# A change to a kernel

A Trainium2 kernel in Tile. Each change is traced through the code before it is run; then its result is given, and at the end why.

## The inputs

From the reference program:

~~~python
D_MODEL = 1024
BATCH = 1
SEQ = 256
DEPTH = 1
FOX_HEADS = 8
FOX_HEAD_DIM = 64
FOX_WIDTH = FOX_HEADS * FOX_HEAD_DIM
RET_HEADS = 4
RET_HEAD_DIM = 128
RET_WIDTH = RET_HEADS * RET_HEAD_DIM
MIX_WIDTH = FOX_WIDTH + RET_WIDTH
D_FF = 4 * D_MODEL
Q_BLOCK = 128
RET_CHUNK = 128
ROPE_BASE = 10000.0
EPS = 1e-6
N_MOD = 6
IN_COLS = 4 * FOX_WIDTH + FOX_HEADS + 4 * RET_WIDTH
DEPTH_2 = 2
NSA_HEADS = 8
NSA_KV_GROUPS = 2
NSA_HPG = NSA_HEADS // NSA_KV_GROUPS
NSA_HEAD_DIM = 64
NSA_WIDTH = NSA_HEADS * NSA_HEAD_DIM
NSA_KV_WIDTH = NSA_KV_GROUPS * NSA_HEAD_DIM
NSA_N_KV = 6
CMP_BLOCK = 32
CMP_STRIDE = 16
SEL_BLOCK = 64
SEL_TOP_N = 16
WINDOW = 512
NSA_QBLOCK = 64
POOL_WINDOWS = (2, 4, 8, 16)
POOL_GROUPS = len(POOL_WINDOWS)
POOL_WIDTH = D_MODEL - NSA_WIDTH
POOL_GROUP_DIM = POOL_WIDTH // POOL_GROUPS
A_IN = NSA_WIDTH + NSA_N_KV * NSA_KV_WIDTH + 3 * NSA_HEADS + POOL_WIDTH
GLA_HEADS = 4
GLA_KEY_WIDTH = D_MODEL // 2
GLA_VAL_WIDTH = D_MODEL
GLA_GATE_RANK = 16
def setup_inputs(seed=0):
    out = dict(first_inputs(seed))
    for name, value in second_inputs(seed + 1).items():
        if name != "x":
            out[name + "_2"] = value
    return out
def setup_inputs(seed=0):
    import zlib
    import numpy as np
    out = dict(_drawn_inputs(seed))
    spreads = {}
    factors = {'q_norm_gain': 8.0,
     'k_norm_gain': 8.0,
     'fox_out_gain': 8.0,
     'ret_out_gain': 7.239,
     'a_cmp_pos_2': 7.672,
     'a_cmp_b1_2': 54.69,
     'c_gate_b_2': 5.543}
    for name, (base, spread) in spreads.items():
        noise = np.random.default_rng([zlib.crc32(name.encode()), seed]).standard_normal(out[name].shape)
        drawn = base * np.exp(spread * noise) if base else spread * noise
        out[name] = __import__('jax').numpy.asarray(drawn.astype(out[name].dtype))
    for name, factor in factors.items():
        out[name] = (out[name] * factor).astype(out[name].dtype)
    return out
~~~

## The kernel

This version passes the check below. Parts that the changes do not touch are left out, as marked.

~~~python
# ... lines 1 to 4 stand in the diff
import concourse.tile as tile
from concourse import mybir
from concourse._compat import with_exitstack
F32 = mybir.dt.float32
F32R = mybir.dt.float32r
BF16 = mybir.dt.bfloat16
U8 = mybir.dt.uint8
AF = mybir.ActivationFunctionType
ALU = mybir.AluOpType
AX = mybir.AxisListType
PSUM = bass.MemoryType.PSUM
P = 128
D = 1024
KT = 8
ALPHA = 4 ** 0.25
EPS = 1e-6
# ... lines 21 to 38 stand in the diff
V_END = V_B1 + 2
@with_exitstack
def net(ctx: ExitStack, tc: tile.TileContext, a: dict, out: bass.AP):
    nc = tc.nc
    nc.scalar.preload_act_table_set("natural_log_exp_and_others")
    one = ctx.enter_context(tc.tile_pool(name="one", bufs=1))
    wp = ctx.enter_context(tc.tile_pool(name="wp", bufs=1))
    sp = ctx.enter_context(tc.tile_pool(name="sp", bufs=1))
    ps = ctx.enter_context(tc.tile_pool(name="ps", bufs=1, space=PSUM))
    uid = [0]
    def nm(s):
# ... lines 50 to 57 stand in the diff
        def close(self):
            self.guard.__exit__(None, None, None)
    def sm(n, s="sm", p=P):
        return sp.tile([P, 32], F32, tag="sm", bufs=24, name=nm(s))[:p, :n]
    def yt(s="y"):
        return sp.tile([P, 1024], F32, tag="y", bufs=2, name=nm(s))
    def natt(s="nat"):
        return sp.tile([P, 1024], F32, tag="nat", bufs=2, name=nm(s))
    def h32t():
        return sp.tile([P, 512], F32, tag="h32", bufs=2, name=nm("h32"))
    def xt(s="x"):
        return sp.tile([P, 1024], F32, tag="x", bufs=2, name=nm(s))
    def actT(s):
        return sp.tile([P, KT, 256], F32R, tag="actT", bufs=4, name=nm(s))
    def bank(tag):
        return lambda s="b": ps.tile([P, 512], F32, tag=tag, bufs=2, name=nm(s))
    bankA, bankO, bankL, bankT = (bank(t) for t in "AOLT")
    V, S, G, T = nc.vector, nc.scalar, nc.gpsimd, nc.tensor
    def tt(o, x, y, op, e=None):
        (e or V).tensor_tensor(o, x, y, op=op)
    def mm(o, l, r, start, stop):
        T.matmul(o, l, r, start=start, stop=stop)
    def mm3(o, lhs, rhs, start, stop):
        (lh, ll), (rh, rl) = lhs, rhs
        mm(o, lh, rl, start, False)
        mm(o, ll, rh, False, False)
        mm(o, lh, rh, False, stop)
    cst = one.tile([P, C_END], F32, name="cst")
    vec = one.tile([P, V_END], F32, name="vec")
    xs = [xt("x0"), xt("x1")]
    nc.sync.dma_start(vec, a["vec"])
    for t in range(2):
        nc.sync.dma_start(xs[t], a["x"][t * P:(t + 1) * P, :])
    nc.sync.dma_start(cst[:, :C_BTRI], a["cst"][:, :C_BTRI])
    ident = cst[:, C_ID:C_ID + P]
    tri = cst[:, C_TRI:C_TRI + P]
    ones = cst[:, C_ONE:C_ONE + P]
    identb = one.tile([P, P], BF16, name="identb")
    maskb = one.tile([P, P], BF16, name="maskb")
    glam = one.tile([P, P], U8, name="glam")
    def load(src, n):
# ... lines 99 to 106 stand in the diff
        return hi, lo
    def split(raw, n, e=None):
        hi, lo = wtile(n)
        S.copy(hi, raw)
        tt(lo, raw, hi.bitcast(F32), ALU.subtract, e)
        return hi, lo
    def rstd(v, n):
        y = sm(n, "rs")
        w = sm(n, "rw")
        S.activation(w, v, AF.Ln)
        S.activation(y, w, AF.Exp, scale=-0.5)
        if n == 1:
            V.tensor_scalar(w, y, y, v, op0=ALU.mult, op1=ALU.mult)
        else:
            tt(w, y, y, ALU.mult)
            tt(w, w, v, ALU.mult)
        V.tensor_scalar(w, w, -0.5, 1.5, op0=ALU.mult, op1=ALU.add)
        r = sm(n, "rr")
        tt(r, y, w, ALU.mult)
        return r
    def bc(v, n):
        return v.unsqueeze(2).to_broadcast([v.shape[0], v.shape[1], n])
    def g3(x, k):
        return x.rearrange("p (k n) -> p k n", k=k)
    def transposes(src, n=4):
        pt = bankT()
        for i in range(n):
            T.transpose(pt[:, i * P:(i + 1) * P], src[:, i * P:(i + 1) * P], ident)
        return pt
    def split_T(src, t, hi, lo, g=None, b=None, k0=0, nk=8):
        for h in range(nk // 4):
            pt = g3(transposes(src[:, h * 512:(h + 1) * 512]), 4)
            ks = slice(k0 + 4 * h, k0 + 4 * h + 4)
            ho, lo_ = hi[:, ks, t * P:(t + 1) * P], lo[:, ks, t * P:(t + 1) * P]
            if g is None:
                S.copy(ho, pt)
                tt(lo_, pt, ho.bitcast(F32), ALU.subtract)
                continue
            h32 = g3(h32t(), 4)
            tt(h32, pt, bc(g[:, ks], P), ALU.mult)
            if b is not None:
                tt(h32, h32, bc(b[:, ks], P), ALU.add)
            S.copy(ho, h32)
            tt(lo_, h32, ho.bitcast(F32), ALU.subtract)
    def pair(hi, lo, k, t):
        return hi[:, k, t * P:(t + 1) * P], lo[:, k, t * P:(t + 1) * P]
# ... lines 153 to 162 stand in the diff
    def proj_ts(h, us, t, bank=bankA):
        acc = bank("pj")
        for k in range(KT):
            mm3(acc[:, :us.ncol], pair(*h, k, t), us.get(k), k == 0, k == KT - 1)
        return acc
    def proj_ws(h, src, idx, bank=bankA):
        acc = bank("pw")
        for j in range(2):
            hi, lo = unit(src[idx + j, :, :1024], 1024)
            hi, lo = g3(hi, KT), g3(lo, KT)
            o = acc[:, j * 256:(j + 1) * 256]
            for k in range(KT):
                mm(o, hi[:, k], h[1][:, k], k == 0, False)
                mm(o, lo[:, k], h[0][:, k], False, False)
                mm(o, hi[:, k], h[0][:, k], False, k == KT - 1)
        return g3(acc, 2)
    cs = one.tile([P, 8], F32, name="cs")
    e8 = sm(8)
    S.activation(e8, vec[:, V_C:V_C + 8], AF.Exp, scale=-1.0)
    V.tensor_scalar(e8, e8, 1.0, None, op0=ALU.add)
# ... lines 183 to 193 stand in the diff
        S.activation(junk, x, AF.Square, accum_out=ss)
        v = sm(1)
        V.tensor_scalar(v, ss, 1.0 / D, EPS, op0=ALU.mult, op1=ALU.add)
        return rstd(v, 1)
    p0 = Scratch("p0")
    hA = (actT("hAh"), actT("hAl"))
# ... lines 200 to 202 left out
    ffp = bankT("ffp")
    def ada_load(kb):
        raws[kb] = [p0("ra0", 1024, 6) for _ in range(2)]
# ... lines 206 to 211 left out
    def weights(kb):
        e = G if kb < KT - 1 else V
        ws = wts[kb] = []
        for raw, n in zip(wraw.pop(kb), (1024, 512)):
            hi, lo = wtile(n)
            S.copy(hi, raw)
            for c in range(0, n, 512):
                cs_ = slice(c, c + 512)
# ... lines 220 to 229 left out
    def modulate(kb):
        accA = ada.pop(kb)
        pm = bankT("pm")
        for j in range(2):
            mm(pm[:, j:j + 1], accA[:, j * P:(j + 1) * P], ones[:, 0:1], True, True)
        for j in range(2):
            S.activation(modc[:, j * 8 + kb:j * 8 + kb + 1], pm[:, j:j + 1], AF.Identity,
                         bias=modb[:, j * 8 + kb:j * 8 + kb + 1])
# ... lines 238 to 244 left out
    def project(kb):
        cols = wts.pop(kb)
# ... lines 247 to 264 left out
    with tc.manual_schedule():
        rs = [rms_scale(xs[t], t) for t in range(2)]
        xn = [p0("xn", 1024, 2) for _ in range(2)]
# ... lines 268 to 281 left out
        for kb in range(KT):
# ... lines 283 to 292 left out
            if kb + 2 < KT:
                ada_fma(kb + 2)
            if kb + 1 < KT:
                low(kb + 1)
            if kb + 2 < KT:
                weights(kb + 2)
    nc.sync.dma_start(cst[:, C_BTRI:], a["cst"][:, C_BTRI:])
    G.tensor_copy(identb, ident)
    G.tensor_copy(maskb, cst[:, C_MASK:C_MASK + P])
    G.tensor_copy(glam, cst[:, C_GLA:C_GLA + P])
    p0.close()
# ... lines 304 to 310 stand in the diff
                V.tensor_scalar(acc, raw, c, None, op0=ALU.mult)
            else:
# ... lines 313 to 332 stand in the diff
    gq = one.tile([P, 1], F32, name="gq")
    V.tensor_scalar(gq[0:64], vec[0:64, V_GQ:V_GQ + 1], 0.125, None, op0=ALU.mult)
    V.tensor_scalar(gq[64:66], vec[64:66, V_GQ:V_GQ + 1], 1.0, None, op0=ALU.mult)
    logf, fqT, fkT, fv = {}, {}, {}, {}
    def fox_in(t):
        fft = p1("fft", P, 1, p=8)
        V.tensor_copy(fft, ffp[0:8, t * P:(t + 1) * P])
        res = p1("aug", 1056, 2).rearrange("p (j h n) -> p j h n", j=2, h=8)
        for j in range(2):
            V.memset(res[:, j, :, 64 + j], 1.0)
            S.copy(res[:, j, :, 0:64], g3(accs[t, j], 8))
        fv[t] = p1("fv", 512, 2)
# ... lines 345 to 351 left out
        S.activation(w, w, AF.Exp, scale=-1.0)
        S.activation(w, w, AF.Ln, bias=1.0)
        lf = one.tile([P, 8], F32, name=f"logf{t}")
        V.scalar_tensor_tensor(lf, z, 0.0, w, op0=ALU.min, op1=ALU.subtract)
        logf[t] = lf
        ss = sm(16)
# ... lines 358 to 375 left out
        for j, (d, g) in enumerate(((fqT, gq), (fkT, vec[:, V_GK:V_GK + 1]))):
            d[t] = p1("fT", 1024, 4)
            for h in range(2):
                pt = bankT("fpt")
# ... lines 380 to 385 left out
        S.activation(o, src, AF.Exp, scale=-1.0)
        S.activation(o, o, AF.Ln, bias=1.0)
        S.activation(o, o, AF.Exp, scale=-1.0)
        return o
    def fox_core(t):
        nk = t + 1
# ... lines 392 to 394 left out
        for b in range(8 // hb):
# ... lines 396 to 405 left out
            for i in range(hb):
                h = b * hb + i
                S.activation(g3(p, hb)[:, i], g3(lg, hb)[:, i], AF.Exp, bias=nmx[:, i:i + 1],
                             accum_out=rs[:, h:h + 1])
            pt = transposes(p)
# ... lines 411 to 422 left out
        ss = sm(8)
        V.tensor_reduce(ss, g3(sq, 8), axis=AX.X, op=ALU.add)
# ... lines 425 to 440 left out
    def ret_rope(t, j, acc):
# ... lines 442 to 450 left out
        pt = transposes(o)
        rT[t, j] = p1("rT", 512, 4)
        S.copy(rT[t, j], pt)
    def ret_core(t):
        sts = []
        sbs = p1("aug", 1056, 2)
        for m in range(t + 1):
            st = bankL("st")
            for h in range(4):
                hs = slice(h * P, (h + 1) * P)
# ... lines 461 to 465 left out
        for h in range(4):
            hs = slice(h * P, (h + 1) * P)
# ... lines 468 to 470 left out
    def head_rms(o, nh, inv, eps, sq, ro):
        S.activation(sq, o, AF.Square)
        ss = sm(nh)
        V.tensor_reduce(ss, g3(sq, nh), axis=AX.X, op=ALU.add)
        V.tensor_scalar(ss, ss, inv, eps, op0=ALU.mult, op1=ALU.add)
        r = rstd(ss, nh)
        tt(g3(ro, nh), g3(o, nh), bc(r, 512 // nh), ALU.mult)
        return ro
    def ret_out(t, ro, rg):
        s = sigmoid(rg, p1("sig", 512, 1))
        tt(s, s, rg, ALU.mult)
        tt(ro, ro, s, ALU.mult)
        split_T(ro, t, *mixed, g=gmix, k0=4, nk=4)
    for t in range(2):
        fox_in(t)
    grp = [Units(a["w_in_b"], 4 * i, 512, 2) for i in range(5)]
    for k in (0, 2):
# ... lines 488 to 494 stand in the diff
    fo[0] = fox_core(0)
    for j in range(2):
        for t in range(2):
            ret_rope(t, j, proj_ts(hA, grp[j], t))
    fo[1] = fox_core(1)
    for t in range(2):
        acc = proj_ts(hA, grp[2], t)
        rv[t] = p1("rv", 512, 2)
        S.copy(rv[t], acc)
    for t in range(2):
        ro[t] = ret_core(t)
    for t in range(2):
        fox_out(t, fo[t], proj_ts(hA, grp[3], t, bankL))
    for t in range(2):
        ret_out(t, ro[t], proj_ts(hA, grp[4], t, bankL))
    class OutProj:
        def __init__(self, src, m):
            self.src, self.m, self.us, self.acc, self.n = src, m, {}, {}, {}
        def part(self, t, ks):
            if t not in self.acc:
                self.acc[t] = [(bankA, bankO)[t]("wo") for _ in range(2)]
                self.n[t] = 0
            for k in ks:
                if k not in self.us:
                    self.us[k] = unit(self.src[k], 1024)
                hi, lo = self.us[k]
                self.n[t] += 1
                for c in range(2):
# ... lines 523 to 531 stand in the diff
            r = pm("relu", 512, 2)[:, :src.shape[1]]
# ... lines 533 to 550 stand in the diff
            r = relu2(u, acc.rearrange("p a n -> p (a n)"))
            uT[p] = (pm("uh", 512, 5, F32R), pm("ul", 512, 5, F32R))
            S.activation(uT[p][0], r, AF.Square)
# ... lines 554 to 618 stand in the diff
            x = natt()
# ... lines 620 to 667 stand in the diff
    cw2 = one.tile([64, P], F32, name="cw2")
    nc.sync.dma_start(cw2, a["cmp_w2"])
    acc = proj_ws(hC, a["a_in_ws"], 0)
    stk = p2("stk", 1024, 1).rearrange("p (k g n) -> p k g n", k=2, g=2)
    for g in range(2):
        src = acc[64 * g:64 * g + 64]
        S.copy(stk[0:64, :, g, :], src)
        V.tensor_copy(stk[64:128, :, g, 0:255], src[:, :, 1:256])
    acc = proj_ws(hC, a["a_in_ws"], 2)
    kTg = [p2("kTg", 512, 2) for _ in range(2)]
    for g in range(2):
        (S.copy if g == 0 else V.tensor_copy)(kTg[g][0:64], acc[64 * g:64 * g + 64].rearrange("p a n -> p (a n)"))
    qTn = [p2("qTn", 1024, 2) for _ in range(2)]
    for b in range(2):
        acc = proj_ws(hC, a["a_in_ws"], 4 + 2 * b)
        for t in range(2):
            for par in range(2):
                src = acc[64 * par:64 * par + 64, :, t * P:(t + 1) * P]
                dst = qTn[t][0:64].rearrange("p (h n) -> p h n", h=8)[:, 4 * b + par:4 * b + par + 3:2]
# ... lines 687 to 691 left out
    for j in range(2):
        for g in range(2):
            s0 = stk[:, j, g, :]
            src = bass.AP(s0.tensor, s0.offset, [s0.ap[0], [2, 16], [16, 15]])
# ... lines 696 to 706 left out
    V.tensor_scalar(hw, hw, 0.044715, 1.0, op0=ALU.mult, op1=ALU.add)
    tt(hw, hw, hx, ALU.mult)
    S.activation(hw, hw, AF.Exp, scale=-2.0 * math.sqrt(2.0 / math.pi))
    V.tensor_scalar(hw, hw, 1.0, None, op0=ALU.add)
# ... lines 711 to 720 left out
    def nsa_core(t):
        nk = t + 1
# ... lines 723 to 731 left out
        V.tensor_reduce(mx, w3, axis=AX.X, op=ALU.max)
# ... lines 733 to 736 left out
        V.tensor_reduce(fc, w3, axis=AX.X, op=ALU.add)
# ... lines 738 to 742 left out
        for b in range(2):
            pt = bankT("pct")
# ... lines 745 to 747 left out
        for g in range(2):
# ... lines 749 to 754 left out
            for i in range(0, 4, 2 // nk):
                hs = list(range(i, i + 2 // nk))
# ... lines 757 to 763 left out
                mm(md, identb, maskb[:, None, :].to_broadcast([P, 2 * len(hs), P]), False, True)
                nm_ = sm(4)
                nb = 2 * len(hs)
                V.tensor_reduce(nm_[:, :nb], g3(lg, nb), axis=AX.X, op=ALU.max, negate=True)
                p = p2("np", 512, 2)
                rs = sm(4)
                for q in range(nb):
                    S.activation(g3(p, nb)[:, q], g3(lg, nb)[:, q], AF.Exp, bias=nm_[:, q:q + 1],
                                 accum_out=rs[:, q:q + 1])
                f = sm(4)
                V.reciprocal(f[:, :nb], rs[:, :nb])
                h0 = 4 * g + i
                tt(f[:, :nb].rearrange("p (h b) -> p h b", b=2), f[:, :nb].rearrange("p (h b) -> p h b", b=2),
# ... lines 777 to 786 stand in the diff
                        (S.copy if (br + k) % 2 else V.tensor_copy)(dst, pt[:, :, br, k])
            for br in range(2):
                for k in range(nk):
                    for par in range(2):
                        rhs = g3(pTs[br][k], 4)[:, par:par + 3:2]
                        mm(oP[par], vkv[k][:, br * P + g * 64:br * P + g * 64 + 64], rhs, False, br == 1 and k == t)
            ho, lo = (m[:, 2 * g:2 * g + 2, t * P:(t + 1) * P] for m in mixB)
            src = g3(o[:, 0:256], 2)
# ... lines 795 to 802 stand in the diff
    pw = p2("pw", 512, 1)
    nc.sync.dma_start(pw, a["pool_w"])
    for g in range(4):
        gs = slice(g * P, (g + 1) * P)
        pr = bankA("pr")
        mm(pr[:, 0:P], un[0][:, gs], poA[:, g * 256:g * 256 + P], True, True)
        mm(pr[:, P:256], un[0][:, gs], poA[:, g * 256 + P:g * 256 + 256], True, False)
        mm(pr[:, P:256], un[1][:, gs], poB[:, gs], False, True)
        rT_ = p2("prT", 256, 2)
        V.tensor_copy(rT_, pr[:, :256])
        py = bankA("py")
        mm(py[:, :256], pw[:, gs], rT_, True, True)
        sc_ = vec[:, V_PSC + g:V_PSC + g + 1]
        S.activation(mixB[0][:, 4 + g], py[:, :256], AF.Identity, scale=sc_)
        V.scalar_tensor_tensor(mixB[1][:, 4 + g], py[:, :256], sc_, mixB[0][:, 4 + g].bitcast(F32),
                               op0=ALU.mult, op1=ALU.subtract)
    op = OutProj(a["a_out"], mixB)
# ... lines 820 to 848 stand in the diff
        z = bankO("gz")
        mm(z, aT, gw2[0:17], True, True)
        w = p3("loga", 512, 2)
        S.activation(w, z, AF.Abs)
        S.activation(w, w, AF.Exp, scale=-1.0)
        S.activation(w, w, AF.Ln, bias=1.0)
        V.scalar_tensor_tensor(w, z, 0.0, w, op0=ALU.min, op1=ALU.subtract)
        loga[t] = w
        pb = bankL("gb")
        for h in range(4):
            hs = slice(h * P, (h + 1) * P)
            mm(pb[:, hs], w[:, hs], cst[:, C_BTRI:C_BTRI + P], True, True)
        E[t], Ei[t] = p3("E", 512, 2), p3("Ei", 512, 2)
        S.activation(E[t], pb, AF.Exp)
        S.activation(Ei[t], pb, AF.Exp, scale=-1.0)
        bl_ = sm(4)
        V.tensor_copy(bl_, g3(pb, 4)[:, :, 63])
        kuE[t] = p3("kuE", 256, 2)
# ... lines 867 to 882 stand in the diff
    kT0 = p3("kT0", 512, 1)
    for b in range(2):
        acc = proj_ws(hE, a["c_in_k"], 2 * b)
        for t in range(2):
            src = acc[:, :, t * P:(t + 1) * P]
            hs = slice(2 * b, 2 * b + 2)
            tt(g3(ktT[t], 4)[:, hs], src, g3(Ei[t], 4)[:, hs], ALU.mult)
            tt(g3(kuT[t], 4)[:, hs], src[:, :, 0:64], g3(kuE[t], 4)[:, hs], ALU.mult)
        S.copy(g3(kT0, 4)[:, 2 * b:2 * b + 2], acc[:, :, 0:P])
    sf = bankL("sf")
    mm(sf, cst[:, C_SUF:C_SUF + P], loga[0], True, True)
    sfe = p3("sfe", 512, 1)
    S.activation(sfe, sf, AF.Exp)
    ks = p3("ks", 512, 1)
# ... lines 897 to 904 left out
    for b in range(2):
        acc = proj_ws(hE, a["c_in_q"], 2 * b)
        for t in range(2):
            hs = slice(2 * b, 2 * b + 2)
# ... lines 909 to 911 left out
    def gla_core(t):
        pa = bankL("att")
        po = bankT("off")
        for h in range(4):
            hs = slice(h * P, (h + 1) * P)
# ... lines 917 to 919 left out
        at = p3("at", 512, 2)
# ... lines 921 to 929 left out
        for b in range(2):
            o = bankO("go")
            for i in range(2):
                h = 2 * b + i
                os_ = slice(i * 256, (i + 1) * 256)
                mm(o[:, os_], at[:, h * P:(h + 1) * P], vt[t][:, h * 256:(h + 1) * 256], True, t == 0)
                if t == 1:
                    mm(o[:, os_], qx[:, h * P:(h + 1) * P], state[:, h * 256:(h + 1) * 256], False, True)
            res.append(head_rms(o, 2, 1.0 / 256, LN_EPS, p3("sq", 512, 2), p3("go", 512, 4)))
# ... lines 939 to 941 left out
    ru = [Units(a["c_in_r"], 4 * i, 512, 2) for i in range(2)]
    for b in range(2):
        for t in range(2):
            acc = proj_ts(hE, ru[b], t)
            s = sigmoid(acc, p3("gs", 512, 2))
            tt(s, s, acc, ALU.mult)
# ... lines 948 to 969 stand in the diff
    c = np.zeros((P, C_END), f)
    c[:, C_ID:C_ID + P] = np.eye(P)
    c[:, C_TRI:C_TRI + P] = j[:, None] <= j[None, :]
    c[:, C_ONE:C_ONE + P] = 1.0
    same = (j[:, None] // 64) == (j[None, :] // 64)
    c[:, C_BTRI:C_BTRI + P] = ((j[:, None] <= j[None, :]) & same) / 16.0
    c[:, C_SUF:C_SUF + P] = (j[:, None] > j[None, :]) / 16.0
    c[:, C_MASK:C_MASK + P] = np.where(j[:, None] >= j[None, :], 0.0, NEG)
    c[:, C_GLA:C_GLA + P] = (j[:, None] <= j[None, :]) & same
    end = np.arange(15) * 16 + 31
    for t in range(2):
        ok = end[None, :] <= (t * P + j)[:, None]
        c[:, C_CMPA + 16 * t:C_CMPA + 16 * t + 15] = np.where(ok, 0.0, NEG)
# ... lines 983 to 998 left out
def _arrays(i):
    f = np.float32
    A = np.ascontiguousarray
    i = {k: np.asarray(v) for k, v in i.items()}
    c, rope, dec, pool = _constants()
    def cols(v, n):
        return v.reshape(n, P).T
    def ts(w, nk):
        n = w.shape[1]
        return w.reshape(KT // nk, nk, P, n).transpose(0, 2, 1, 3).reshape(KT // nk, P, nk * n)
    def ws(w):
        n = w.shape[1] // P
        return w.reshape(KT, P, n, P).transpose(2, 1, 0, 3).reshape(n, P, 1024)
    def pad(us):
        m = max(u.shape[2] for u in us)
# ... lines 1014 to 1020 stand in the diff
    v[0:64, V_GQ] = i["q_norm_gain"][0]
# ... lines 1022 to 1029 stand in the diff
    v[0:64, V_B1:V_B1 + 2] = i["a_cmp_b1_2"][0].T
    wa = i["w_ada"][0]
    m = wa[:, :2048].reshape(2, 4, P, 2, KT, P).transpose(4, 0, 2, 1, 3, 5).reshape(KT, 2, P, 1024)
    rest = wa.reshape(KT, P, 6, 1024)[:, :, (2, 3, 4, 5)].transpose(2, 0, 1, 3)
    wi = i["w_in"][0]
    fq, fk, fv, fog = (wi[:, 512 * n:512 * n + 512] for n in range(4))
    ff = wi[:, 2048:2056]
    rq, rk, rv, rg = (wi[:, 2056 + 512 * n:2056 + 512 * n + 512] for n in range(4))
    aw = i["a_w_in_2"][0]
    kv = aw[:, 512:1280].reshape(1024, 6, P)
    gu = aw[:, 1280:]
    cw = i["c_w_in_2"][0]
# ... lines 1042 to 1048 stand in the diff
        "w_out": i["w_out"][0].reshape(KT, P, D),
        "ln_nat": np.stack(lns),
        "a_in_ts": pad([ts(np.concatenate([kv[:, 3], kv[:, 5]], 1), 4), ts(gu[:, :268], 4), ts(gu[:, 268:], 4)]),
        "a_in_ws": ws(np.concatenate([kv[:, 0], kv[:, 1], kv[:, 2], kv[:, 4], aw[:, :512]], 1)),
        "cmp_w1": i["a_cmp_w1_2"][0].reshape(2, 16, P, 64).transpose(0, 2, 1, 3).reshape(2, P, 1024),
        "cmp_w2": i["a_cmp_w2_2"][0].transpose(1, 0, 2).reshape(64, P),
        "pool_w": i["a_pool_w_2"][0].transpose(1, 0, 2).reshape(P, 512),
        "a_out": i["a_w_out_2"][0].reshape(KT, P, D),
        "gla_w2": np.concatenate([i["c_gate_w2_2"][0], i["c_gate_b_2"]], 0),
        "c_in_v0": ts(np.concatenate([cw[:, 3072:3088], cw[:, 1024:1280]], 1), 4),
        "c_in_v1": ts(cw[:, 1280:1792], 2),
        "c_in_v2": ts(cw[:, 1792:2048], 4),
        "c_in_k": ws(cw[:, 512:1024]), "c_in_q": ws(cw[:, 0:512]),
        "c_in_r": np.concatenate([ts(cw[:, 2048:2560], 2), ts(cw[:, 2560:3072], 2)], 0),
        "c_out": i["c_w_out_2"][0].reshape(KT, P, D),
    }
# ... lines 1065 to 1072 stand in the diff
    import concourse.bacc as _bacc
    from concourse.bass_utils import run_bass_kernel_spmd as _run
    nc = _bacc.Bacc("TRN2", target_bir_lowering=False, num_devices=1)
    arrays, aps = {}, {}
    for name, x in _arrays(inputs).items():
        arrays[f"in_{name}_dram"] = x
        aps[name] = nc.dram_tensor(f"in_{name}_dram", x.shape, F32, kind="ExternalInput").ap()
    out = nc.dram_tensor("out_0_dram", (256, D), F32, kind="ExternalOutput").ap()
# ... lines 1081 to 1083 left out
    return r.results[0]["out_0_dram"].reshape(1, 256, D)
~~~

## The check

Each version is built for the chip and then run in the instruction-level simulator with its race detector on. The run must end, and the outputs must be finite and agree with the reference within bounds. A version can fail by a data race, a semaphore race, a deadlock, NaN or inf, wrong values, a read of memory that it has not written, or a refusal by the build. The simulator fills memory that was never written with NaN and refuses most reads of bytes that still belong to an earlier tile. Tile gives a tile its slot at its first write; tiles of one tag take their slots in the order in which the code first writes them, while other ready work may be reordered; a deadlock over slots is found when the kernel is built.

## Change 1, to the kernel above

~~~diff
--- before.py
+++ after.py
@@ -1,4 +1,5 @@
 import math
+from functools import partial
 from contextlib import ExitStack
 import numpy as np
 import concourse.bass as bass
@@ -21,18 +22,19 @@
 LN_EPS = 1e-5
 NEG = -1e30
 UNIT = 1088
+NTS = 3
+ENGINES = {mybir.EngineType.PE, mybir.EngineType.DVE, mybir.EngineType.Activation, mybir.EngineType.Pool}
 C_ID, C_TRI, C_ONE, C_BTRI, C_SUF, C_MASK, C_GLA = (128 * i for i in range(7))
 C_CMPA = 896
 C_CMPM = C_CMPA + 32
 C_END = C_CMPM + 32
 V_C = 0
 V_BADA = V_C + 8
-V_GMIX = V_BADA + 48
+V_GMIX = V_BADA + 16
 V_GQ = V_GMIX + 8
 V_GK = V_GQ + 1
 V_BF = V_GK + 1
-V_LN = V_BF + 8
-V_PSC = V_LN + 64
+V_PSC = V_BF + 8
 V_NG = V_PSC + 4
 V_POS = V_NG + 8
 V_B1 = V_POS + 32
@@ -50,8 +52,8 @@
         uid[0] += 1
         return f"{s}_{uid[0]}"
     class Scratch:
-        def __init__(self, name):
-            self.guard = tc.tile_pool(name=name, bufs=1, reuse_waits="tile")
+        def __init__(self, name, side="left"):
+            self.guard = tc.tile_pool(name=name, bufs=1, side=side, reuse_waits="tile")
             self.pool = self.guard.__enter__()
         def __call__(self, tag, n, bufs, dt=F32, p=P):
             return self.pool.tile([P, n], dt, tag=tag, bufs=bufs, name=nm(tag))[:p]
@@ -99,8 +101,8 @@
         raw = wp.tile([P, UNIT], F32, tag="raw", bufs=3, name=nm("raw"))
         nc.sync.dma_start(raw[:, :n], src)
         return raw[:, :n]
-    def unit(src, n):
-        return split(load(src, n), n)
+    def unit(src, n, e=None):
+        return split(load(src, n), n, e)
     def wtile(n):
         hi = wp.tile([P, UNIT], F32R, tag="wh", bufs=6, name=nm("wh"))[:, :n]
         lo = wp.tile([P, UNIT], F32R, tag="wl", bufs=6, name=nm("wl"))[:, :n]
@@ -153,10 +155,10 @@
     class Units:
         def __init__(self, src, idx, ncol, nk):
             self.src, self.idx, self.ncol, self.nk, self.got = src, idx, ncol, nk, {}
-        def get(self, k):
+        def get(self, k, e=None):
             u = k // self.nk
             if u not in self.got:
-                hi, lo = unit(self.src[self.idx + u, :, :self.nk * self.ncol], self.nk * self.ncol)
+                hi, lo = unit(self.src[self.idx + u, :, :self.nk * self.ncol], self.nk * self.ncol, e)
                 self.got[u] = (g3(hi, self.nk), g3(lo, self.nk))
             hi, lo = self.got[u]
             return hi[:, k % self.nk], lo[:, k % self.nk]
@@ -183,11 +185,10 @@
     r8 = sm(8)
     V.reciprocal(r8, e8)
     tt(cs, vec[:, V_C:V_C + 8], r8, ALU.mult)
-    modb = one.tile([P, 32], F32, name="modb")
-    for i, j in enumerate((0, 1, 3, 4)):
-        V.tensor_scalar(modb[:, i * 8:(i + 1) * 8], vec[:, V_BADA + j * 8:V_BADA + j * 8 + 8],
-                        1.0 if j in (1, 4) else 0.0, None, op0=ALU.add)
-    modc = one.tile([P, 32], F32, name="modc")
+    modb = one.tile([P, 16], F32, name="modb")
+    for j in range(2):
+        V.tensor_scalar(modb[:, j * 8:j * 8 + 8], vec[:, V_BADA + j * 8:V_BADA + j * 8 + 8], float(j), None, op0=ALU.add)
+    modc = one.tile([P, 16], F32, name="modc")
     def rms_scale(x, t):
         junk = yt("sq")
         ss = sm(1)
@@ -304,7 +305,7 @@
     p1 = Scratch("p1")
     def ada_vec(i, acc):
         for k in range(KT):
-            raw = natt("rada")
+            raw = yt("rada")
             nc.sync.dma_start(raw, a["w_ada_r"][i, k])
             c = cs[:, k:k + 1]
             if k == 0:
@@ -313,20 +314,15 @@
                 V.tensor_scalar(raw, raw, c, None, op0=ALU.mult)
                 tt(acc, acc, raw, ALU.add, G)
             yield
-    def gate_bc(j, g):
+    def mod_bc(j, g, plus=0.0):
         for h in range(2):
             hs = slice(h * 512, (h + 1) * 512)
             row = h32t()[0:1]
-            nc.sync.dma_start(row, a["b_gate"][j:j + 1, hs])
+            nc.sync.dma_start(row, a["b_ada_r"][j:j + 1, hs])
             tt(g[0:1, hs], g[0:1, hs], row, ALU.add)
             pt = bankT("pg")
             mm(pt, ones, g[:, hs], True, True)
-            S.copy(g[:, hs], pt)
-    def mod_cols(j, acc):
-        pt = bankT("pm")
-        for k in range(KT):
-            mm(pt[:, k:k + 1], acc[:, k * P:(k + 1) * P], ones[:, 0:1], True, True)
-        tt(modc[:, j * 8:j * 8 + 8], pt[:, :8], modb[:, j * 8:j * 8 + 8], ALU.add)
+            S.activation(g[:, hs], pt, AF.Identity, bias=plus)
     def run(g):
         for _ in g:
             pass
@@ -488,7 +484,7 @@
         grp[0].get(k)
     gm = one.tile([P, 1024], F32, name="gm")
     run(ada_vec(0, gm))
-    sfa, cfa = yt("sfa"), yt("cfa")
+    sfa, cfa = natt("sfa"), natt("cfa")
     run(ada_vec(1, sfa))
     run(ada_vec(2, cfa))
     fo, ro = {}, {}
@@ -523,9 +519,58 @@
                     cs_ = slice(c * 512, (c + 1) * 512)
                     mm3(self.acc[t][c], pair(*self.m, k, t), (hi[:, cs_], lo[:, cs_]), self.n[t] == 1, self.n[t] == KT)
             return self.acc[t]
-    def mlp(w1a, w1b, w2, h, done, side=None):
-        NTS = 2
-        LATE = 3
+    HALF = [slice(0, 512), slice(512, 1024)]
+    def half_T(src, t, c, h):
+        pt = g3(transposes(src[:, HALF[c]]), 4)
+        yield
+        ho, lo = (x[:, 4 * c:4 * c + 4, t * P:(t + 1) * P] for x in h)
+        S.copy(ho, pt)
+        tt(lo, pt, ho.bitcast(F32), ALU.subtract)
+    def norm_T(t, src, r, first, last, h):
+        first(0)
+        rr = r()
+        last(0, rr)
+        yield
+        p0_, p1_ = half_T(src, t, 0, h), half_T(src, t, 1, h)
+        next(p0_)
+        first(1)
+        last(1, rr)
+        yield
+        next(p1_)
+        run(p0_)
+        yield
+        run(p1_)
+    def handover(acc0, steps, chain_, units, todo):
+        V_, G_ = V, G
+        with tc.manual_schedule(engines=ENGINES):
+            g = chain_(0, acc0)
+            next(g)
+            steps[0]()
+            units[0](G_)
+            steps[1]()
+            next(g)
+            units[1](G_)
+            steps[2]()
+            steps[3]()
+            next(g)
+            steps[4]()
+            next(g)
+            units[2](V_)
+            acc1 = steps[5]()
+            units[3](G_)
+            run(g)
+            g = chain_(1, acc1)
+            next(g)
+            units[4](G_)
+            todo[0]()
+            next(g)
+            units[5](G_)
+            for f in todo[1:-1]:
+                f()
+            next(g)
+            todo[-1]()
+            run(g)
+    def mlp(op, ks, chain_, w1a, w1b, w2, h, done, side=None):
         uT = {}
         pm = Scratch(nm("pm"))
         def relu2(o, src):
@@ -533,18 +578,28 @@
             S.activation(r, src, AF.Relu)
             tt(o, r, r, ALU.mult)
             return r
-        for t in range(2):
-            for p in range(NTS):
-                if t == 0:
-                    uT[p] = (pm("uh", 512, 5, F32R), pm("ul", 512, 5, F32R))
-                    uT[p, "w"] = Units(w1a, 2 * p, 256, 4)
-                acc = proj_ts(h, uT[p, "w"], t, bankL)
-                r = pm("ur", 256, 2)
-                relu2(r, acc[:, :256])
-                pt = g3(transposes(r, 2)[:, :256], 2)
-                ho, lo = (g3(x, 2)[:, :, t * P:(t + 1) * P] for x in uT[p])
-                S.copy(ho, pt)
-                tt(lo, pt, ho.bitcast(F32), ALU.subtract)
+        ua = [Units(w1a, 2 * p, 256, 4) for p in range(NTS)]
+        ur = {}
+        def ts_pair(t, p):
+            acc = proj_ts(h, ua[p], t, bankL)
+            ur[t, p] = pm("ur", 256, 4)
+            relu2(ur[t, p], acc[:, :256])
+        def ts_T(t, p):
+            if t == 0:
+                uT[p] = (pm("uh", 512, 5, F32R), pm("ul", 512, 5, F32R))
+            pt = g3(transposes(ur[t, p], 2)[:, :256], 2)
+            ho, lo = (g3(x, 2)[:, :, t * P:(t + 1) * P] for x in uT[p])
+            S.copy(ho, pt)
+            tt(lo, pt, ho.bitcast(F32), ALU.subtract)
+        acc0 = op.part(0, ks)
+        handover(acc0, [partial(op.part, 1, (k,)) for k in ks], chain_,
+                 [partial(ua[i // 2].get, 4 * (i % 2)) for i in range(6)],
+                 [partial(ts_pair, 0, p) for p in range(NTS)])
+        for p in range(NTS):
+            ts_T(0, p)
+            ts_pair(1, p)
+        for p in range(NTS):
+            ts_T(1, p)
         def m1(p):
             acc = proj_ws(h, w1b, 2 * (p - NTS), bankL)
             u = pm("u", 512, 2)
@@ -554,65 +609,74 @@
             tt(uT[p][1], u, uT[p][0].bitcast(F32), ALU.subtract)
         ws = {}
         acc = {}
-        def m2(p, t):
-            for j in range(2):
-                f = 2 * p + j
-                if f not in ws:
-                    ws[f] = unit(w2[f], 1024)
-                hi, lo = ws[f]
-                sl = slice(j * 256 + t * P, j * 256 + (t + 1) * P)
-                for c in range(2):
-                    if (t, c) not in acc:
-                        acc[t, c] = (bankA, bankO)[t]("m2")
-                    cs_ = slice(c * 512, (c + 1) * 512)
-                    mm3(acc[t, c], (uT[p][0][:, sl], uT[p][1][:, sl]), (hi[:, cs_], lo[:, cs_]), f == 0, f == 31)
+        def m2(f, t):
+            p, j = divmod(f, 2)
+            if f not in ws:
+                ws[f] = unit(w2[f], 1024)
+            hi, lo = ws[f]
+            sl = slice(j * 256 + t * P, j * 256 + (t + 1) * P)
+            for c in range(2):
+                if (t, c) not in acc:
+                    acc[t, c] = (bankA, bankO)[t]("m2")
+                mm3(acc[t, c], (uT[p][0][:, sl], uT[p][1][:, sl]), (hi[:, HALF[c]], lo[:, HALF[c]]), f == 0, f == 31)
+            return acc[t, 0], acc[t, 1]
         for p in range(16):
             if p + 2 < 16 and p + 2 >= NTS:
                 m1(p + 2)
-            if p < 16 - LATE:
+            if p < 13:
                 for t in range(2):
-                    m2(p, t)
+                    m2(2 * p, t)
+                    m2(2 * p + 1, t)
             if side is not None:
                 next(side, None)
-        for t in range(2):
-            for p in range(16 - LATE, 16):
-                m2(p, t)
-            done(t, (acc[t, 0], acc[t, 1]))
+        for f in range(26, 32):
+            acc0 = m2(f, 0)
+        steps = [partial(m2, f, 1) for f in range(26, 32)]
+        done(acc0, steps)
         pm.close()
     hB = (actT("hBh"), actT("hBl"))
-    def add_gated(dst, x, banks, g):
-        for c in range(2):
-            cs_ = slice(c * 512, (c + 1) * 512)
-            w = h32t()
-            tt(w, banks[c], g[:, cs_], ALU.mult)
-            tt(dst[:, cs_], w, x[:, cs_], ALU.add)
+    def add_gated(x, banks, g, c):
+        w = h32t()
+        tt(w, banks[c], g[:, HALF[c]], ALU.mult)
+        tt(x[:, HALF[c]], w, x[:, HALF[c]], ALU.add)
     op = OutProj(a["w_out"], mixed)
     for t in range(2):
         op.part(t, (0, 1))
-    gate_bc(0, gm)
-    for t in range(2):
-        add_gated(xs[t], xs[t], op.part(t, range(2, 8)), gm)
-        if t == 0:
-            mod_cols(2, sfa)
-            mod_cols(3, cfa)
-            p1.close()
-        r = rms_scale(xs[t], t)
-        xn = yt("xn")
-        V.tensor_scalar(xn, xs[t], r, None, op0=ALU.mult)
-        split_T(xn, t, *hB, g=modc[:, 24:32], b=modc[:, 16:24])
+    mod_bc(0, gm)
+    mod_bc(1, sfa)
+    mod_bc(2, cfa, 1.0)
+    def chain_m1(t, banks):
+        x, y, ss, v = xs[t], yt("y1"), sm(2), sm(1)
+        for c in range(2):
+            add_gated(x, banks, gm, c)
+            S.activation(y[:, HALF[c]], x[:, HALF[c]], AF.Square, accum_out=ss[:, c:c + 1])
+        V.tensor_scalar(v, ss[:, 0:1], ss[:, 1:2], 1.0 / D, op0=ALU.add, op1=ALU.mult)
+        V.tensor_scalar(v, v, EPS, None, op0=ALU.add)
+        yield
+        def first(c):
+            tt(y[:, HALF[c]], x[:, HALF[c]], cfa[:, HALF[c]], ALU.mult)
+        def last(c, r):
+            V.scalar_tensor_tensor(y[:, HALF[c]], y[:, HALF[c]], r, sfa[:, HALF[c]], op0=ALU.mult, op1=ALU.add)
+        yield from norm_T(t, y, lambda: rstd(v, 1), first, last, hB)
+    p1.close()
     pgf = Scratch("pgf")
     gf = pgf("gf", 1024, 1)
     hC = (actT("hCh"), actT("hCl"))
     def gate_f():
         yield from ada_vec(3, gf)
-        gate_bc(1, gf)
-    def done1(t, banks):
-        add_gated(xs[t], xs[t], banks, gf)
-        split_T(xs[t], t, *hC)
-    mlp(a["m1a"], a["m1b"], a["m1o"], hB, done1, gate_f())
-    pgf.close()
-    def lnv(i):
-        return vec[:, V_LN + i * 8:V_LN + i * 8 + 8]
+        mod_bc(3, gf)
+    def chain_m1o(t, banks):
+        for c in range(2):
+            add_gated(xs[t], banks, gf, c)
+        yield
+        yield
+        p0_, p1_ = half_T(xs[t], t, 0, hC), half_T(xs[t], t, 1, hC)
+        next(p0_)
+        yield
+        next(p1_)
+        run(p0_)
+        yield
+        run(p1_)
     def ln_bc(i):
         r = []
         for j in range(2):
@@ -620,48 +684,59 @@
             nc.sync.dma_start(x, a["ln_nat"][i + j].unsqueeze(0).to_broadcast([P, 1024]))
             r.append(x)
         return r
-    def add_res(y, x, banks, alpha):
-        for c in range(2):
-            cs_ = slice(c * 512, (c + 1) * 512)
-            V.scalar_tensor_tensor(y[:, cs_], x[:, cs_], alpha, banks[c], op0=ALU.mult, op1=ALU.add)
-    def layer_norm(banks, x, alpha=ALPHA):
-        y = yt()
-        st = sm(12)
-        add_res(y, x, banks, alpha)
-        for c in range(2):
-            cs_ = slice(c * 512, (c + 1) * 512)
-            V.bn_stats(st[:, c * 6:c * 6 + 6], y[:, cs_])
-        mv = sm(2)
-        V.bn_aggr(mv, g3(st, 2))
-        v = sm(1)
-        V.tensor_scalar(v, mv[:, 1:2], LN_EPS, None, op0=ALU.add)
-        r = rstd(v, 1)
-        V.tensor_scalar(y, y, mv[:, 0:1], r, op0=ALU.subtract, op1=ALU.mult)
-        return y
-    def ln_step(t, banks, x, i, nat, h, x_new, alpha=ALPHA):
-        z = layer_norm(banks, x, alpha)
-        split_T(z, t, *h, g=lnv(i), b=lnv(i + 1))
-        tt(x_new, z, nat[0], ALU.mult, G)
-        tt(x_new, x_new, nat[1], ALU.add, G)
+    def ln_chain(i, h=None, done=None):
+        nat = ln_bc(i)
+        def run_(t, banks):
+            x, y, st, mv, v = xs[t], yt(), sm(12), sm(2), sm(1)
+            for c in range(2):
+                V.scalar_tensor_tensor(y[:, HALF[c]], x[:, HALF[c]], ALPHA, banks[c], op0=ALU.mult, op1=ALU.add)
+                V.bn_stats(st[:, c * 6:c * 6 + 6], y[:, HALF[c]])
+            V.bn_aggr(mv, g3(st, 2))
+            V.tensor_scalar(v, mv[:, 1:2], LN_EPS, None, op0=ALU.add)
+            yield
+            def first(c):
+                V.scalar_tensor_tensor(y[:, HALF[c]], y[:, HALF[c]], mv[:, 0:1], nat[0][:, HALF[c]],
+                                       op0=ALU.subtract, op1=ALU.mult)
+            def last(c, r):
+                V.scalar_tensor_tensor(x[:, HALF[c]], y[:, HALF[c]], r, nat[1][:, HALF[c]], op0=ALU.mult, op1=ALU.add)
+                if done is not None:
+                    done(t, c, x)
+            if h is not None:
+                yield from norm_T(t, x, lambda: rstd(v, 1), first, last, h)
+                return
+            first(0)
+            first(1)
+            r = rstd(v, 1)
+            last(0, r)
+            last(1, r)
+        return run_
     nsu = [Units(a["a_in_ts"], 2 * i, n, 4) for i, n in ((0, 256), (1, 268), (2, 268))]
-    mixB = (actT("nmh"), actT("nml"))
-    p2 = Scratch("p2")
-    vkv = [p2("vkv", 256, 2) for _ in range(2)]
-    un = [p2("un", 512, 2) for _ in range(2)]
     gat = [one.tile([P, 24], F32, name=f"gat{t}") for t in range(2)]
+    vkv, un = {}, {}
     def nsa_v(t):
+        vkv[t] = q2("vkv", 256, 2)
         S.copy(vkv[t], proj_ts(hC, nsu[0], t)[:, :256])
     def nsa_u0(t):
         acc = proj_ts(hC, nsu[1], t)
+        un[t] = q2("un", 512, 2)
         S.activation(gat[t], acc[:, :24], AF.Exp, scale=-1.0)
+        S.copy(un[t][:, 0:244], acc[:, 24:268])
+    def nsa_u1(t):
+        S.copy(un[t][:, 244:512], proj_ts(hC, nsu[2], t)[:, :268])
+    nsa_in = (nsa_v, nsa_u0, nsa_u1)
+    def m1_done(acc0, steps):
+        handover(acc0, steps, chain_m1o, [partial(nsu[i // 2].get, 4 * (i % 2)) for i in range(6)],
+                 [partial(f, 0) for f in nsa_in])
+    q2 = Scratch("q2", "right")
+    mlp(op, range(2, 8), chain_m1, a["m1a"], a["m1b"], a["m1o"], hB, m1_done, gate_f())
+    pgf.close()
+    p2 = Scratch("p2")
+    mixB = (actT("nmh"), actT("nml"))
+    for f in nsa_in:
+        f(1)
+    for t in range(2):
         V.tensor_scalar(gat[t], gat[t], 1.0, None, op0=ALU.add)
         V.reciprocal(gat[t], gat[t])
-        V.tensor_copy(un[t][:, 0:244], acc[:, 24:268])
-    def nsa_u1(t):
-        V.tensor_copy(un[t][:, 244:512], proj_ts(hC, nsu[2], t)[:, :268])
-    for t in range(2):
-        nsa_v(t)
-        nsa_u0(t)
     cmpw = [p2("cw1", 1024, 2) for _ in range(2)]
     for j in range(2):
         nc.sync.dma_start(cmpw[j], a["cmp_w1"][j])
@@ -777,10 +852,6 @@
                    gv[:, h0:h0 + len(hs), 1:3], ALU.mult)
                 tt(g3(p, nb), g3(p, nb), bc(f[:, :nb], 512 // nb), ALU.mult)
                 pt = transposes(p).rearrange("p (h b k n) -> p h b k n", h=len(hs), b=2, k=nk)
-                for n, hh in enumerate(hs):
-                    for br in range(2):
-                        for k in range(nk):
-                            pass
                 for br in range(2):
                     for k in range(nk):
                         dst = g3(pTs[br][k], 4)[:, i:i + len(hs)]
@@ -795,8 +866,6 @@
             S.copy(ho, src)
             tt(lo, src, ho.bitcast(F32), ALU.subtract)
     nsa_core(0)
-    for t in range(2):
-        nsa_u1(t)
     poA, poB = p2("cw1", 1024, 2), p2("poB", 512, 1)
     nc.sync.dma_start(poA, a["poolc"][:, 0:1024])
     nc.sync.dma_start(poB, a["poolc"][:, 1024:1536])
@@ -820,29 +889,33 @@
     op.part(0, range(4, 8))
     nsa_core(1)
     hD = (actT("hDh"), actT("hDl"))
-    op.part(1, range(4, 8))
-    nat = ln_bc(0)
-    for t in range(2):
-        ln_step(t, op.part(t, range(0, 4)), xs[t], 0, nat, hD, xs[t])
-        if t == 0:
-            p2.close()
+    op.part(1, (4, 5))
+    p2.close()
+    q2.close()
     hE = (actT("hEh"), actT("hEl"))
-    nat2 = ln_bc(2)
-    mlp(a["m2a"], a["m2b"], a["m2o"], hD, lambda t, b: ln_step(t, b, xs[t], 2, nat2, hE, xs[t]))
+    gv_u = [Units(a["c_in_v0"], 0, 272, 4), Units(a["c_in_v1"], 0, 512, 2), Units(a["c_in_v2"], 0, 256, 4)]
+    q3 = Scratch("q3", "right")
+    vt, av = {}, {}
+    def gla_v(i, t):
+        c0, n, o = ((0, 256, 16), (256, 512, 0), (768, 256, 0))[i]
+        acc = proj_ts(hE, gv_u[i], t)
+        if i == 0:
+            vt[t] = q3("vt", 1024, 2)
+            av[t] = sm(16)
+            S.copy(av[t], acc[:, 0:16])
+        S.copy(vt[t][:, c0:c0 + n], acc[:, o:o + n])
+    def m2_done(acc0, steps):
+        handover(acc0, steps, ln_chain(2, hE), [partial(gv_u[0].get, 4 * i) for i in range(2)] +
+                 [partial(gv_u[1].get, 2 * i) for i in range(4)], [partial(gla_v, i, 0) for i in range(2)])
+    mlp(op, (6, 7, 0, 1, 2, 3), ln_chain(0, hD), a["m2a"], a["m2b"], a["m2o"], hD, m2_done)
     p3 = Scratch("p3")
     gw2 = p3("gw2", 512, 1)
     nc.sync.dma_start(gw2[0:17], a["gla_w2"])
     mixC = (actT("gmh"), actT("gml"))
-    gv_u = [Units(a["c_in_v0"], 0, 272, 4), Units(a["c_in_v1"], 0, 512, 2), Units(a["c_in_v2"], 0, 256, 4)]
-    vt = [p3("vt", 1024, 2) for _ in range(2)]
     loga, E, Ei, kuE, bl = {}, {}, {}, {}, {}
     def gla_a(t):
-        acc = proj_ts(hE, gv_u[0], t)
-        av = sm(16)
-        V.tensor_copy(av, acc[:, 0:16])
-        S.copy(vt[t][:, 0:256], acc[:, 16:272])
         pt = bankT("pa")
-        T.transpose(pt[0:16, 0:P], av, ident)
+        T.transpose(pt[0:16, 0:P], av[t], ident)
         aT = p3("aT", P, 2, p=17)
         G.memset(aT, 1.0)
         V.tensor_copy(aT[0:16], pt[0:16, 0:P])
@@ -867,16 +940,12 @@
         for h in range(4):
             S.activation(kuE[t][:, h * 64:h * 64 + 64], pb[:, h * P:h * P + 64], AF.Exp, scale=-1.0,
                          bias=bl_[:, h:h + 1])
-    def gla_v(t, i):
-        c0, n = ((256, 512), (768, 256))[i - 1]
-        acc = proj_ts(hE, gv_u[i], t)
-        (S.copy if i == 1 else V.tensor_copy)(vt[t][:, c0:c0 + n], acc[:, :n])
     gla_a(0)
+    gla_v(2, 0)
     gla_v(0, 1)
     gla_a(1)
-    gla_v(1, 1)
-    for t in range(2):
-        gla_v(t, 2)
+    for i in (1, 2):
+        gla_v(i, 1)
     ktT = [p3("ktT", 512, 2) for _ in range(2)]
     kuT = [p3("kuT", 256, 2) for _ in range(2)]
     qtT = [p3("qtT", 512, 2) for _ in range(2)]
@@ -948,22 +1017,20 @@
             tt(s, s, go[t][b], ALU.mult)
             split_T(s, t, *mixC, g=vec[:, V_NG:V_NG + 8], k0=4 * b, nk=4)
     hF = (actT("hFh"), actT("hFl"))
-    p3.close()
     op = OutProj(a["c_out"], mixC)
     for t in range(2):
         op.part(t, range(0, 2))
-    nat = ln_bc(4)
-    for t in range(2):
-        ln_step(t, op.part(t, range(2, 8)), xs[t], 4, nat, hF, xs[t])
-    natF = ln_bc(6)
-    def final(t, banks):
-        z = layer_norm(banks, xs[t])
-        for c in range(2):
-            cs_ = slice(c * 512, (c + 1) * 512)
-            tt(z[:, cs_], z[:, cs_], natF[0][:, cs_], ALU.mult)
-            tt(z[:, cs_], z[:, cs_], natF[1][:, cs_], ALU.add)
-            nc.sync.dma_start(out[t * P:(t + 1) * P, cs_], z[:, cs_])
-    mlp(a["m3a"], a["m3b"], a["m3o"], hF, final)
+    p3.close()
+    q3.close()
+    def store(t, c, x):
+        nc.sync.dma_start(out[t * P:(t + 1) * P, HALF[c]], x[:, HALF[c]])
+    def m3_done(acc0, steps):
+        ch = ln_chain(6, done=store)
+        run(ch(0, acc0))
+        for f in steps:
+            acc1 = f()
+        run(ch(1, acc1))
+    mlp(op, range(2, 8), ln_chain(4, hF), a["m3a"], a["m3b"], a["m3o"], hF, m3_done)
 def _constants():
     f = np.float32
     j = np.arange(P)
@@ -1014,7 +1081,7 @@
         return np.concatenate([np.pad(u, ((0, 0), (0, 0), (0, m - u.shape[2]))) for u in us], 0)
     v = np.zeros((P, V_END), f)
     v[:, V_C:V_C + 8] = cols(i["c"][0], 8)
-    v[:, V_BADA:V_BADA + 48] = cols(i["b_ada"][0], 48)
+    v[:, V_BADA:V_BADA + 16] = cols(i["b_ada"][0][:2048], 16)
     v[:, V_GMIX:V_GMIX + 4] = cols(i["fox_out_gain"][0].reshape(-1), 4)
     v[:, V_GMIX + 4:V_GMIX + 8] = cols(i["ret_out_gain"][0].reshape(-1), 4)
     v[:, V_GQ:V_GQ + 2] = 1.0
@@ -1022,8 +1089,6 @@
     v[0:64, V_GK] = i["k_norm_gain"][0]
     v[:, V_BF:V_BF + 8] = i["b_forget"][0][None]
     lns = [i[n][l] for l in range(2) for n in ("ln1_g_2", "ln1_b_2", "ln2_g_2", "ln2_b_2")]
-    for n, x in enumerate(lns):
-        v[:, V_LN + 8 * n:V_LN + 8 * n + 8] = cols(x, 8)
     v[:, V_PSC:V_PSC + 4] = cols(i["a_pool_scale_2"][0], 4)
     v[:, V_NG:V_NG + 8] = np.tile(cols(i["c_norm_g_2"][0], 2), (1, 4))
     v[:, V_POS:V_POS + 32] = i["a_cmp_pos_2"][0].reshape(2, 16, P).transpose(2, 0, 1).reshape(P, 32)
@@ -1042,7 +1107,7 @@
     r = {
         "x": i["x"][0], "vec": v, "cst": c, "rope": rope, "dec": dec, "poolc": pool,
         "w_ada_m": m, "w_ada_r": rest,
-        "b_gate": i["b_ada"][0].reshape(6, 1024)[[2, 5]],
+        "b_ada_r": i["b_ada"][0].reshape(6, 1024)[2:],
         "w_in_a": np.concatenate([fq, fk, fv], 1).reshape(KT, P, 1536),
         "w_ff": ff.reshape(KT, P, 8).transpose(1, 0, 2).reshape(P, 64),
         "w_in_b": np.concatenate([ts(w, 2) for w in (rq, rk, rv, fog, rg)], 0),
@@ -1065,8 +1130,9 @@
     for n, (w1, w2) in enumerate(((i["w_mlp_in"][0], i["w_mlp_out"][0]),
                                   (i["mlp_w1_2"][0], i["mlp_w2_2"][0]),
                                   (i["mlp_w1_2"][1], i["mlp_w2_2"][1]))):
-        r[f"m{n + 1}a"] = np.concatenate([ts(w1[:, 256 * p:256 * p + 256], 4) for p in range(2)], 0)
-        r[f"m{n + 1}b"] = ws(w1[:, 512:])
+        c = 256 * NTS
+        r[f"m{n + 1}a"] = np.concatenate([ts(w1[:, p:p + 256], 4) for p in range(0, c, 256)], 0)
+        r[f"m{n + 1}b"] = ws(w1[:, c:])
         r[f"m{n + 1}o"] = w2.reshape(32, P, D)
     return {k: A(x.astype(f, copy=False)) for k, x in r.items()}
 def kernel(**inputs):
~~~

### Trace

1. Hunks in order.
- Constants: `NTS = 3`; the `V_*` columns shrink (`V_BADA` keeps 16, `V_LN` goes).
- `Scratch` gains `side`; `unit` and `Units.get` gain an engine.
- `modb` and `modc` drop to 16 columns.
- `ada_vec` stages through tag `y`; `sfa`, `cfa` move to tag `nat`; `mod_bc` replaces `gate_bc` and `mod_cols`.
- `half_T`, `norm_T`, `handover` are new. `mlp` takes `op, ks, chain_`; tag `ur` has 4 buffers; `m2` goes per `f`.
- `chain_m1`, `chain_m1o`, `ln_chain` replace the old norm steps.
- NSA inputs go to right-side pool `q2`, GLA values to `q3`; a dead loop is removed.
- The output projection after NSA uses `ks = (6, 7, 0, 1, 2, 3)`; `gla_v(i, t)` is reordered.
- Host arrays: `b_ada_r`, `m{n}a`, `m{n}b`.

2. Host and column indices. `w_ada_r` holds chunks (2, 3, 4, 5) and `b_ada_r` holds rows 2 to 5. `mod_bc(0, gm)`, `(1, sfa)`, `(2, cfa, 1.0)`, `(3, gf)` therefore match `ada_vec(0..3)`. `modulate` uses `j*8+kb`, at most 15, inside 16 columns. `m{n}a` has 3 × 2 units and `ua[p]` starts at `2*p`; `m1(p)` reads `2*(p-3)` of the part after column 768. These agree.

3. Engines of the new operands. `units[..](G_)` makes `tt(lo, raw, hi.bitcast(F32), ..., G)` run on GpSimd. All three operands are SBUF tiles from `wp`, so the Trainium skill's rule that GpSimd cannot touch PSUM is not broken. The `rada` adds on `G` are SBUF as well.

4. Does `handover` deadlock on `wh`/`wl` (6 buffers each) at the first call? `op.part(0, range(2,8))` writes six units, k = 2..7; units 0 and 1 have both readers behind them. `steps[0]` is the last reader of k = 2, then `units[0]` needs one slot: free. `steps[1]` precedes `units[1]`, and steps 2 to 4 precede `units[2]`. `steps[5]` precedes `units[3]`. By `units[5]` all six belong to `ua`. `ts_pair(1, 0)` is the last reader of the first two, and it comes before `m1(3)`. No stall follows.

5. Tag `ur`, 4 slots: `ur[0,0..2]` take three, `ur[1,0]` the fourth. `ur[1,1]` needs `ur[0,0]`, already read by `ts_T(0,0)`. Tag `T`: `half_T` opens two banks, and both are drained by `run(p0_)` and `run(p1_)` before chain 1 opens its own. Tag `uh`, 5 slots: at p = 12, `m1(14)` is written while 12 and 13 live. At the end 13, 14, 15 live. All fit.

6. First-MLP `done`: `m2(f, 0)` for f = 26..31 holds six `wh` slots, and `steps` are `m2(f, 1)`. The interleave is that of step 4, with six `nsu` units. `todo` calls `nsa_v(0)`, `nsa_u0(0)`, `nsa_u1(0)`, then `f(1)` in the same order. The t = 1 readers release the slots, and nothing asks for a seventh before them.

7. The output projection after NSA. `op.part(0, range(4, 8))` still stands before `nsa_core(1)`, so `n[0] = 4` with k = 4, 5, 6, 7 accumulated for t = 0. `op.part(1, (4, 5))` gives `n[1] = 2`. Then `mlp(op, (6, 7, 0, 1, 2, 3), ...)` runs `acc0 = op.part(0, ks)`. Does anything skip k already done? `part` tests only `if k not in self.us`, which guards the load, not the matmuls. For t = 0, k = 6 and 7 are multiplied a second time. `n[0]` runs 5, 6, 7, 8 (stop, at k = 1), 9, 10. On a chip `last_mm` does not stop later accumulation, so k = 2, 3 still add there. Rows 0..127 thus count two of eight K tiles twice. Row tile t = 1 ends at 8 correctly. That makes finite, wrong rows on a chip, if the program ever runs there.

8. GLA values. `m2_done` passes `gv_u[0].get` for k = 0, 4 (2 units, nk = 4) and `gv_u[1].get` for k = 0, 2, 4, 6 (4 units, nk = 2). That is 6 `wh` and 6 `wl` tiles. `todo` runs `gla_v(0, 0)` and `gla_v(1, 0)`. After the MLP all six slots still belong to `gv_u[0]` and `gv_u[1]`, because t = 1 has not read them.

9. The order that follows is `gla_a(0)`, `gla_v(2, 0)`, `gla_v(0, 1)`, `gla_a(1)`, then `gla_v(1, 1)`, `gla_v(2, 1)`. `gla_v(2, 0)` calls `gv_u[2].get(0)`, so `S.copy(hi, raw)` is the first write of a seventh `wh` tile. Which slot can it get? `gv_u[0]`'s units are last read in `gla_v(0, 1)` and `gv_u[1]`'s in `gla_v(1, 1)`, both later in the code.

10. Could the scheduler run `gla_v(0, 1)` ahead and free a slot? Its matmuls write `acc = bank("pj")`, tag `A`. `gla_v(2, 0)` also draws its `acc` from tag `A`, earlier in the code. Tiles of one tag are first written in code order, so the accumulator of `gla_v(0, 1)` cannot be written before that of `gla_v(2, 0)`. The latter's first matmul reads `lo`/`hi` of the seventh unit. The two free banks of `A` do not help, as the order itself blocks.

11. The cycle is: the seventh `wh` write waits for a release by the matmuls of `gla_v(0, 1)` or `gla_v(1, 1)`; those wait for their `A` tile; that tile waits for the `A` tile of `gla_v(2, 0)`, which waits for the seventh `wh`. The removed order ran the t = 1 readers of `gv_u[0]` and `gv_u[1]` before any `gv_u[2]` unit, so it had no such cycle.

12. Remaining places. `q3`'s `vt` tag has 2 buffers for two tiles. `av[t]` is an `sm` tile out of 24, read soon after. `store` reads `x` after `last` wrote it. Nothing there changes the ranking.

13. Weighing: two faults stand. The slot cycle of steps 8 to 11 follows from tag order alone and is met when the kernel is built. The double count of step 7 would give wrong values on a chip, but only in a program that runs. The forecast is a deadlock over `wh`, with the double count as the second candidate should the builder break the cycle.

Verdict before the run: it deadlocks (chance of passing: 4 in 100).

### Result

The version deadlocked.

~~~text
DeadlockException: Deadlock detected!
Tile wh_1328_6857 (needed by I-6859, InstTensorCopy from kernel.py::112) is waiting for a slot of tag 'wh' of pool 'wp' (bufs=6); all of that tag's slots are held by wh_1279_6636, wh_1285_6658, wh_1290_6696, wh_1293_6708, wh_1300_6726, wh_1309_6771.
Tile raw_1358_7039 (needed by I-7040, InstDMACopy from kernel.py::102) is waiting for a slot of tag 'raw' of pool 'wp' (bufs=3); all of that tag's slots are held by raw_1327_6855, raw_1330_6873, raw_1355_7009.
Tile nat_1806_9526 (needed by I-9527, InstDMACopy from kernel.py::684) is waiting for a slot of tag 'nat' of pool 'sp' (bufs=2); all of that tag's slots are held by nat_1476_7649, nat_1477_7651.
If the tiles on a line above must be live at the same time, raise bufs= for their tag or give some of them another tag.
  line 1147, in kernel: with tile.TileContext(nc) as tc:
~~~

## Trying a fix

Steps 8 to 11 found it: `wh_1328` is the seventh tile, asked for by `gla_v(2, 0)`, and the six holders `wh_1279` to `wh_1309` are the units of `gv_u[0]` and `gv_u[1]`. Step 7's double count is mended too, since it would show next.

~~~diff
--- before.py
+++ after.py
@@ -887,5 +887,5 @@
                                op0=ALU.mult, op1=ALU.subtract)
     op = OutProj(a["a_out"], mixB)
-    op.part(0, range(4, 8))
+    op.part(0, (4, 5))
     nsa_core(1)
     hD = (actT("hDh"), actT("hDl"))
@@ -942,6 +942,6 @@
                          bias=bl_[:, h:h + 1])
     gla_a(0)
+    gla_v(0, 1)
     gla_v(2, 0)
-    gla_v(0, 1)
     gla_a(1)
     for i in (1, 2):
~~~

`gla_v(0, 1)` is the last reader of the two units of `gv_u[0]`, so it frees two `wh` and two `wl` slots, exactly what `gv_u[2]` needs. The waits on `raw` and `nat` should go with it. With `(4, 5)` both row tiles enter the MLP at count 2 and end at 8, with six units live. The main risk is a numerical or race fault that the build never reached. Chance of passing: 82 in 100.

The patched version passed the check.

The run confirms that the two hunks together pass; the patched version was not run on a chip. The reorder removes the slot cycle; it gives up starting `gla_v(2, 0)` before `gla_v(0, 1)`. Neither hunk was tested alone. The `(4, 5)` hunk removes the second multiplication by the code's count, and gives up t = 0's k = 6 and 7 before `nsa_core(1)`. Moving `gla_v(2, 0)` after `gla_v(1, 1)` would also break the cycle.

## Why change 1 failed

The deciding rule is the stated one that tiles of one tag are first written in code order: it holds the accumulator of `gla_v(0, 1)`, in tag `A`, behind that of `gla_v(2, 0)`. In the old kernel both t = 1 reads, in `gla_a(1)` and `gla_v(1, 1)`, preceded the third group, so all six units had been read before a seventh was wanted.

On a chip. The build stops while the instructions are being ordered, so no program exists and nothing reaches a chip.

The trace in hindsight. The forecast of a deadlock over `wh` was right, and steps 8 to 11 decided it.

Step 7's second fault stands in the failing code, but its effect was not run, because the build stopped first. The patched version no longer has it: t = 0 takes `(4, 5)` and then the six k of `ks`, eight accumulations in all. No deciding step rested on left-out lines.

To carry over. When prefetching weight units into a shared tag and moving their consumers, count the live units against `bufs` and check that enough of the old units can have their last reader before the first write of the next unit. A last reader that stands earlier in the code is the plain case. One that stands later can still free the slot if it can be reordered ahead, but not if it waits on that write, for instance through accumulators of one tag.
